# A change to a kernel

A Trainium2 kernel in raw Bass. Each change is traced through the code before it is run; then its result is given, and at the end why.

## The inputs

From the reference program:

~~~python
D_MODEL = 2048
BATCH = 1
SEQ = 256
DEPTH = 1
DEC_BATCH = 8
DEC_SEQ = 8
PAST_LEN = 2048
PAGE_SIZE = 128
MIX_WIDTH = D_MODEL
POOL_WIDTH = MIX_WIDTH // 2
POOL_WINDOWS = (2, 4, 8, 16)
POOL_GROUP = POOL_WIDTH // len(POOL_WINDOWS)
POOL_BUF = max(POOL_WINDOWS) - 1
RWKV_WIDTH = MIX_WIDTH - POOL_WIDTH
HEAD_DIM = 64
N_HEADS = RWKV_WIDTH // HEAD_DIM
DECAY_LORA = 64
AAA_LORA = 64
GATE_LORA = 160
SHIFT_WIDTH = 3 * RWKV_WIDTH + DECAY_LORA + AAA_LORA + GATE_LORA
PROJ_WIDTH = POOL_WIDTH + SHIFT_WIDTH
LNX_EPS = 64e-5
RMS_EPS = 1e-6
N_EXPERTS = 16
N_EXPERT_GROUPS = 4
EXPERTS_PER_GROUP = N_EXPERTS // N_EXPERT_GROUPS
TOP_K = 2
GROUP_SCORE_K = 2
D_EXPERT = D_MODEL // 2
MOE_BLOCK = 128
kernel_name = "hybrid_pool_rwkv7_moe_adaln_step"
~~~

The reference program's inputs, by name, type and shape:

~~~text
x_prompt: float32 [1, 256, 2048]
x_sample: float32 [8, 8, 2048]
state_wkv: float32 [1, 8, 16, 64, 64]
state_pool: float32 [1, 8, 15, 1024]
state_shift: float32 [1, 8, 3360]
c_prompt: float32 [1, 2048]
c_sample: float32 [8, 2048]
w_ada: float32 [1, 2048, 12288]
b_ada: float32 [1, 12288]
norm1_g: float32 [1, 2048]
norm2_g: float32 [1, 2048]
w_in: float32 [1, 2048, 4384]
w_pool: float32 [1, 4, 256, 256]
pool_scale: float32 [1, 1024]
mu_shift: float32 [1, 3360]
w0: float32 [1, 1024]
w2: float32 [1, 64, 1024]
a0: float32 [1, 1024]
a2: float32 [1, 64, 1024]
g2: float32 [1, 160, 1024]
k_k: float32 [1, 1024]
k_a: float32 [1, 1024]
r_k: float32 [1, 1024]
lnx_w: float32 [1, 1024]
lnx_b: float32 [1, 1024]
w_out: float32 [1, 2048, 2048]
w_router: float32 [2048, 16]
b_router: float32 [16]
w_gate: float32 [1, 16, 2048, 1024]
w_up: float32 [1, 16, 2048, 1024]
w_down: float32 [1, 16, 1024, 2048]
final_g: float32 [2048]
~~~

## The kernel

This version passes the check below. Parts that the changes do not touch are left out, as marked.

~~~python
from contextlib import ExitStack
import concourse.bass as bass
from concourse import mybir
from concourse.alu_op_type import AluOpType as ALU
ACT = mybir.ActivationFunctionType
AX = mybir.AxisListType
F32 = mybir.dt.float32
I32 = mybir.dt.int32
U32 = mybir.dt.uint32
P = 128
D = 2048
KT = D // P
NP_TOK, NB, NL = 256, 8, 8
T = NP_TOK + NB * NL
TILES = [(0, 128), (128, 128), (256, 64)]
NC9 = 1 + NB
# ... lines 17 to 19 left out
RW = 1024
HD = 64
PAIRS = RW // P
SH = 3 * RW + 64 + 64 + 160
PROJ = PW + SH
C = 64
NCH = T // C
EXT = BUF + NP_TOK
EXTS = BUF + NL
ZS = 1 + NL
ZW = 1 + NP_TOK + NB * ZS
# ... lines 31 to 37 left out
DECAY = 0.6065306597126334
K_MU, K_W0, K_A0, K_KK, K_KA, K_RK, K_LW, K_LB = 0, 3, 4, 5, 6, 7, 8, 9
# ... lines 40 to 42 left out
SH_A, SC_A, GT_A, SH_M, SC_M, GT_M = (k * KT for k in range(6))
def at(first, n=1):
    return slice(first, first + n) if isinstance(first, int) else bass.ds(first, n)
def earlier(eng, sem, turns, each=1):
    if not isinstance(turns, int) or turns > 0:
        eng.wait_ge(sem, turns * each)
class Order:
    def __init__(self, eng, sem, base=0):
        self.eng, self.sem, self.base, self.n = eng, sem, base, 0
    def did(self, ins):
        self.n += 1
        ins.then_inc(self.sem, 1)
        return ins
    def settle(self):
        self.eng.wait_ge(self.sem, self.base + self.n)
# ... lines 58 to 70 left out
def build(nc, A, O):
    ctx = ExitStack()
    with ctx:
# ... lines 74 to 80 left out
        PS = ctx.enter_context(nc.psum_tensor("PS", [P, 8, 512], F32))
        ident = sb("ident", [P, P])
        eps = sb("eps", [P, 2])
        PT = sb("PT", [P, P])
# ... lines 85 to 88 left out
        ring = sb("ring", [P, 6 * UNIT])
# ... lines 90 to 103 stand in the diff
        prep = ExitStack()
# ... lines 105 to 110 left out
        past_pe, past_ve, past_pool = (sem(n) for n in "past_pe past_ve past_pool".split())
# ... lines 112 to 119 left out
def phase_a(nc, A, O, sb, sem, sc, G):
    PS, ident, eps, PT, bT, adaT, silT = (G[k] for k in "PS ident eps PT bT adaT silT".split())
    hT, wbuf, abuf, sprevT, spT, onesb, onesd, asum = (G[k] for k in "hT wbuf abuf sprevT spT onesb onesd asum".split())
# ... lines 123 to 133 left out
        gs = G["gs"]
# ... lines 135 to 215 left out
            def turn(i):
                pe.wait_ge(ada_copied, i + 1)
                ada_turn(nc, PS[:, 3, :], asum, ident).then_inc(ada_mm, 1)
# ... lines 219 to 265 left out
            def ada_store(i):
                ve.wait_ge(ada_mm, i + 1)
                nc.vector.tensor_reduce(asum4[:, :, :], ada_parts(PS[:, 3, :]), AX.X, ALU.add).then_inc(ada_red, 1)
                ve.wait_ge(ada_red, i + 1)
                nc.vector.tensor_tensor(adaT[:, at(i * 4, 4), :], asum4[:, :, :],
                                        bT[:, at(i * 4, 4)].unsqueeze(2).broadcast_to([P, 4, NC9]),
                                        ALU.add).then_inc(ada_psum_free, 1)
# ... lines 273 to 321 left out
def modulate(nc, ve, o, hT, gs, sh, here=None, done=None):
    for k0 in range(0, KT, 4):
# ... lines 324 to 332 left out
        if done is not None:
            ve.sem_inc(done, 1)
def ext_prompt(e, k0=0, n=NP_TOK):
# ... lines 336 to 343 stand in the diff
    PS, ident, eps, PT, bT, adaT, silT, catT = (G[k] for k in "PS ident eps PT bT adaT silT catT".split())
    hT, wbuf, abuf, sprevT, spT, onesb, onesd, asum = (
        G[k] for k in "hT wbuf abuf sprevT spT onesb onesd asum".split())
    w_in, w_ada, ld_w = G["w_in"], G["w_ada"], G["ld_w"]
    past_pe, past_ve, past_pool = G["past_pe"], G["past_ve"], G["past_pool"]
    shift_out = G["shift_out"]
    W = [PS[:, 4 + b, :] for b in range(4)]
    with ExitStack() as es:
# ... lines 352 to 354 left out
        EW = EXT + NB * EXTS
        sraw, s0t, sfin, sout = (t(n, [P, NB, C]) for n in "sraw s0t sfin sout".split())
        ext, sa, sb_ = (x_[:, :, :].rearrange("p b i -> p (b i)")[:, 0:EW] for x_ in (sout, s0t, sfin))
# ... lines 358 to 361 left out
        late = t("late", [P, 2048])
# ... lines 363 to 373 stand in the diff
        lz, lzd = t("lz", [P, ZW]), bv
        w2a2, g2a, g2b = t("w2a2", [P, 2, P]), t("g2a", [P, P]), t("g2b", [P, P])
        pc, pomk = t("pc", [P, 10]), t("pomk", [P, 1])
# ... lines 377 to 382 stand in the diff
        ptok = bk[:, :, :, :].rearrange("p c x t -> p (c x t)")[:, 0:512]
# ... lines 384 to 392 stand in the diff
         ld_lora, ld_sraw, ld_a2) = s(
            "k_iota k_masks k_zero pre_mm pre_ev w_used pool_in pooled_ok t_pool2 t_pt ptok_ok ld_wp "
# ... lines 395 to 407 stand in the diff
        shrow = abuf[0:NC9].rearrange("p u k n -> p (u k n)")
# ... lines 409 to 415 left out
        UBASE = [len(range(j, NPRE, 3)) for j in range(3)]
        span = lambda b, n: PS[:, 4 + b:4 + b + (n + 511) // 512, :].rearrange("p b n -> p (b n)")[:, 0:n]
        half = [slice(C * h, C * h + C) for h in range(2)]
        cut = lambda x_: x_.rearrange("p (c t) -> p c t", t=C)
        def mix_out(act, g):
            act.wait_ge(t_pool, g + 1)
            for m_ in range(2):
                m = nc.scalar.activation(catT[:, 2 * g + m_, :], W[m_][:, 0:T], ACT.Copy,
                                         scale=PT[:, R_PS + 2 * g + m_:R_PS + 2 * g + m_ + 1])
            m.then_inc(mix_ev, 1)
        def masks(ve, o):
            ve.wait_ge(k_iota, 6)
            tt, ts = nc.vector.tensor_tensor, nc.vector.tensor_scalar
# ... lines 429 to 437 left out
            for n in range(6):
                o.settle()
                o.did(ts(mf[:, 0:C], mx[:, 0:C], float(2 ** n), None, ALU.is_ge))
                o.did(ts(mg[:, 0:C], mx[:, 0:C], float(2 ** (n + 1)), None, ALU.is_lt))
# ... lines 442 to 449 stand in the diff
                o.did(tt(lvl_n[:, n, :], mf[:, 0:C], mg[:, 0:C], ALU.mult))
# ... lines 451 to 458 left out
        def _(sp):
# ... lines 460 to 486 left out
            for dst, r0, nr in (("shift_p", 0, 1), ("shift_s", 1, NB)):
                sp.dma_start(O[dst][0], shrow[r0:r0 + nr, 0:SH]).then_inc(shift_out, 16)
        @block.gpsimd
        def _(pool):
# ... lines 491 to 494 left out
            for h in range(2):
# ... lines 496 to 507 stand in the diff
                nc.gpsimd.memset(rc[:, g, w - 1:], 1.0 / w)
# ... lines 509 to 513 left out
            nc.gpsimd.dma_start(g2b[0:32, :], A["g2"][0, P:160, 0:P]).then_inc(ld_lora, 16)
            nc.gpsimd.dma_start(g2a[:, :], A["g2"][0, 0:P, 0:P]).then_inc(ld_lora, 16)
            nc.gpsimd.dma_start(w2a2[0:64, 0, :], A["w2"][0, :, 0:P]).then_inc(ld_lora, 16)
            nc.gpsimd.dma_start(w2a2[64:P, 1, :], A["a2"][0, :, 0:P]).then_inc(ld_lora, 16)
            nc.gpsimd.dma_start(sraw[:, :, :], state_in[0:P]).then_inc(ld_sraw, 16)
            for hf in range(2):
                pool.wait_ge(ptok_ev, hf + 1)
                pool.dma_start(O["pool_p"][0, 0, :, 512 * hf:512 * hf + 512], ptok[C - BUF:C, :]).then_inc(out_p, 16)
                pool.dma_start(O["pool_s"][0, :, BUF - NL:BUF, 512 * hf:512 * hf + 512], ptok[C:P, :]).then_inc(out_p, 16)
# ... lines 523 to 529 stand in the diff
                o.did(nc.gpsimd.tensor_copy(inv[:, :, :], irep))
                for h, r in enumerate(half):
                    o.settle()
                    pool.sem_inc(past_pool, 1)
                    o.did(nc.gpsimd.tensor_copy(invt[r, :, h, :], irep[r]))
# ... lines 535 to 556 stand in the diff
                    nc.gpsimd.dma_start(g2b[0:32, :], A["g2"][0, P:160, at(n * P, P)]).then_inc(ld_lora, 16)
                    nc.gpsimd.dma_start(g2a[:, :], A["g2"][0, 0:P, at(n * P, P)]).then_inc(ld_lora, 16)
                    nc.gpsimd.dma_start(w2a2[0:64, 0, :], A["w2"][0, :, at(n * P, P)]).then_inc(ld_lora, 16)
                    nc.gpsimd.dma_start(w2a2[64:P, 1, :], A["a2"][0, :, at(n * P, P)]).then_inc(ld_lora, 16)
                    pool.wait_ge(t_s0, i + 1)
                    nc.gpsimd.dma_start(sraw[:, :, :], state_in[at(n * P, P)]).then_inc(ld_sraw, 16)
# ... lines 563 to 583 left out
            pool.wait_ge(out_w, 16 * 5 * PAIRS)
            pool.wait_ge(out_p, 16 * 5)
        @block.tensor
        def _(pe):
            def project(j, k, i):
# ... lines 589 to 595 stand in the diff
                if k == 0:
                    pe.wait_ge(G["s_wo"][j], 16)
                    pe.wait_ge(z_done, i + 1)
                elif k == KT - 2:
                    pe.wait_ge(fin, i)
# ... lines 601 to 639 left out
            def ada(i, ch, u):
                pe.wait_ge(ld_a2[u], 16 * (2 * i + ch + 1))
                if u == 0:
                    earlier(pe, a_red, 2 * i + ch)
                ada_half(nc, PS[:, 3, :], silT, abuf, u).then_inc(a_half, 1)
            def turn(i, ch):
                pe.wait_ge(a_cp, 2 * i + ch + 1)
                ada_turn(nc, PS[:, 3, :], asum, ident).then_inc(a_turn, 1)
            def pair(i, last):
                units = iter([(j, k) for j in (1, 0, 2) for k in range(KT - 1)] if last else
                             [(j, k) for j in (1, 0, 2) for k in range(KT)])
                def fill(n):
                    for _, (j, k) in zip(range(n), units):
                        if last:
                            mixed(j, k, i)
                        else:
                            project(j, k, i)
# ... lines 657 to 664 left out
                nc.tensor.matmul(W[2][:, 0:T], w2a2[:, 1, :], lwa[:, :], start=True, stop=True).then_inc(l_a, 1)
                earlier(pe, ln_ev, i, 2)
                nc.tensor.matmul(W[3][:, 0:T], g2a[:, :], lg1[:, :], start=True, stop=False)
                nc.tensor.matmul(W[3][:, 0:T], g2b[:, :], lg2[:, :], start=False, stop=True).then_inc(l_g, 1)
                ada(i, 0, 0)
                pe.wait_ge(sq_ok, i + 1)
                pe.wait_ge(s0_ev, i + 1)
# ... lines 672 to 697 stand in the diff
                m.then_inc(t_mm, 1)
                def each(bank, left, right, start, stop):
                    for c in range(NCH):
                        for h, r in enumerate(half):
                            m = nc.tensor.matmul(W[bank][r, c * C:(c + 1) * C], left(c, h), right(c, h),
                                                 start=(start and c == 0), stop=(stop and c == NCH - 1),
# ... lines 704 to 737 stand in the diff
                                             s0t[:, b, :], ra[:, 4, h, :, 8 * b:8 * b + 8],
# ... lines 739 to 742 left out
                for h, r in enumerate(half):
                    m = nc.tensor.matmul(W[2][r, 4 * C:5 * C], sgy[:, 1, :], ident[:, r], start=False, stop=False,
                                         skip_group_check=True)
                m.then_inc(t_g, 1)
# ... lines 747 to 753 stand in the diff
                    if c:
# ... lines 755 to 764 left out
                    for x_ in now:
                        for h, r in enumerate(half):
# ... lines 767 to 772 stand in the diff
                    for h, r in enumerate(half):
                        m = nc.tensor.matmul(W[1][r, 0:C], bkt[:, c, r], uv[:, c, r], start=True, stop=True,
                                             skip_group_check=True)
                    m.then_inc(t_st, 1)
                    for x_ in now:
                        for h, r in enumerate(half):
                            m = nc.tensor.matmul(W[3][r, x_ * C:(x_ + 1) * C], uv[:, x_, r], mm[:, x_, h, 0, :],
                                                 start=False, stop=(c == 3), skip_group_check=True)
# ... lines 781 to 793 stand in the diff
                nc.tensor.transpose(W[2][0:C, 0:P], st[:, :], ident[:, :])
# ... lines 795 to 806 stand in the diff
            pair(PAIRS - 1, True)
# ... lines 808 to 814 stand in the diff
                    m.then_inc(t_sh, 1)
# ... lines 816 to 820 left out
        def _(act):
# ... lines 822 to 839 left out
            nc.scalar.copy(ptok[:, :], W[2]).then_inc(ptok_ev, 1)
# ... lines 841 to 843 left out
            act.wait_ge(lzs_ok, 3)
# ... lines 845 to 850 stand in the diff
                    nc.scalar.copy(z3[:, j, 1 + NP_TOK:ZW].rearrange("p (b l) -> p b l", l=ZS)[:, :, 1:ZS],
                                   PS[:, j, NP_TOK:T].rearrange("p (b l) -> p b l", l=NL)).then_inc(z_ev, 1)
                act.wait_ge(t_s0, i + 1)
# ... lines 854 to 858 left out
                m.then_inc(s0_ev, 1)
                act.wait_ge(pc_ok, i + 1)
                act.wait_ge(l_q, i + 1)
                nc.scalar.activation(sg[:, :], W[1][:, 0:T], ACT.Sigmoid, bias=pc[:, K_W0:K_W0 + 1]).then_inc(lev, 1)
# ... lines 863 to 868 stand in the diff
                nc.scalar.activation(rn[:, :], rn[:, :], ACT.Exp, scale=-0.5).then_inc(ss_ev, 1)
# ... lines 870 to 899 stand in the diff
                    now = slice(0, 5, 4) if c == 0 else slice(c, c + 1)
                    act.wait_ge(t_g, 4 * i + c + 1)
# ... lines 902 to 917 stand in the diff
            pair(PAIRS - 1, True)
            act.wait_ge(t_sh, 1)
            nc.scalar.copy(shrow[:, 0:16 * P], PS[0:NC9, 3:7, :].rearrange("p b n -> p (b n)")).then_inc(sh_ev, 1)
# ... lines 921 to 924 left out
        def _(ve):
# ... lines 926 to 929 left out
            for q in range(8):
# ... lines 931 to 933 left out
                for n in range(g + 1):
                    dst, lo, d = (sa, sb_)[n % 2], 2 ** (n + 1) - 1, 2 ** n
# ... lines 936 to 951 left out
            for r, (q, n, dst) in enumerate(((8, P, lwa), (9, P, lg1), (10, 32, lg2))):
# ... lines 953 to 966 left out
                                                     op0=ALU.mult, op1=ALU.add))
# ... lines 968 to 981 stand in the diff
                    zc = z3[:, js, 1 + NP_TOK:ZW].rearrange("p j (b l) -> p j b l", l=ZS)
                    o.did(nc.vector.tensor_tensor(zd[:, js, NP_TOK:T].rearrange("p j (b l) -> p j b l", l=NL),
                                                  zc[:, :, :, 0:NL], zc[:, :, :, 1:ZS], ALU.subtract))
                    o.settle()
# ... lines 986 to 992 stand in the diff
                differ(slice(1, 2))
                shifted(1, zk[:, :])
                o.settle()
# ... lines 996 to 1033 stand in the diff
                    m = nc.vector.scalar_tensor_tensor(out=ra[r_, :, h, 1, :], in0=cut(kk[r_, :]), scalar=-1.0,
                                                       in1=cut(lame[r_, :]), op0=ALU.mult, op1=ALU.mult)
# ... lines 1036 to 1044 stand in the diff
                    return nc.vector.copy_predicated(dst, nc_, src)
                ve.wait_ge(t_mm, i + 1)
# ... lines 1047 to 1050 left out
                ve.sem_inc(abd_ok, 1)
                ve.wait_ge(rst, i + 1)
# ... lines 1053 to 1086 stand in the diff
                    nc.vector.tensor_copy(uv[0:C, now, 0:C], cut(W[0][:, 0:T])[0:C, now, :]).then_inc(u_ev, 1)
                    ve.wait_ge(t_st, 4 * i + c + 1)
# ... lines 1089 to 1094 left out
                    if c < 3:
                        ve.wait_ge(st_ok, 4 * i + c + 1)
# ... lines 1097 to 1115 stand in the diff
                o.did(nc.vector.tensor_tensor(yw[:, :], yw[:, :], cse[:, :], ALU.mult))
                o.settle()
                o.did(nc.vector.tensor_scalar(yw[:, :], yw[:, :], PT[:, at(8 * K_LW + i)], PT[:, at(8 * K_LB + i)],
                                              ALU.mult, ALU.add))
                o.settle()
                o.did(nc.vector.tensor_tensor(yw[:, :], yw[:, :], bv[:, :], ALU.add))
                o.settle()
                nc.vector.tensor_tensor(catT[:, at(i + 8), :], yw[:, :].unsqueeze(1), gg[:, :].unsqueeze(1), ALU.mult
                                        ).then_inc(fin, 1)
            def ada_store(i, ch, o, last):
                ve.wait_ge(a_turn, 2 * i + ch + 1)
                o.did(nc.vector.tensor_reduce(a4[:, :, :], ada_parts(PS[:, 3, :]), AX.X, ALU.add))
                o.settle()
                ve.sem_inc(a_red, 1)
                rows = at(32 + 4 * (2 * i + ch), 4)
                o.did(nc.vector.tensor_tensor(adaT[:, rows, :], a4[:, :, :],
                                              bT[:, rows].unsqueeze(2).broadcast_to([P, 4, NC9]), ALU.add))
            pair(0, False)
# ... lines 1134 to 1140 stand in the diff
    x2 = sb("x2", [P, 3, D])
# ... lines 1142 to 1161 left out
     x_ok, p2, w_own, sq_ok, f_own, fin_own) = (
# ... lines 1163 to 1177 left out
    mg = mt("mg", [P, KT, T])
# ... lines 1179 to 1667 left out
            def turned(b):
                ve.wait_ge(t_xt, b + 1)
                for q in range(2):
                    m = nc.vector.tensor_copy(xt[:, 8 * q:8 * q + 8, :].rearrange("p (h m) s -> p m h s", h=2),
                                              PS[:, 6 + q, :].rearrange("p (m h s) -> p m h s", m=4, h=2))
                m.then_inc(xt_ev, 1)
# ... lines 1674 to 1765 left out
def kernel(**inputs):
# ... lines 1767 to 1772 left out
    O = {n: nc.dram_tensor(f"out_{n}", shape, F32, kind="ExternalOutput").ap() for n, shape in OUTPUTS}
# ... lines 1774 to 1776 left out
~~~

## The check

Each version is built for the chip and then run in the instruction-level simulator with its race detector on. The run must end, and the outputs must be finite and agree with the reference within bounds. A version can fail by a data race, a semaphore race, a deadlock, NaN or inf, wrong values, a read of memory that it has not written, or a refusal by the build. The simulator fills memory that was never written with NaN and refuses most reads of bytes that still belong to an earlier tile.

## Change 1, to the kernel above

~~~diff
--- before.py
+++ after.py
@@ -90,14 +90,14 @@
         cut, taken = {}, 0
         for name, shape in (("hT", (KT, T)), ("abuf", (2, KT // 2, 512)), ("sprevT", (27, NB)), ("spT", (8, NB * BUF)),
                             ("asum", (512,)), ("onesb", (P,)), ("onesd", (P,)), ("gs", (KT, NC9)),
-                            ("zs", (NCH, C)), ("gs_", (NCH, C)), ("sgy", (2, C)), ("a4", (4, NC9))):
+                            ("mask_a", (NCH, C)), ("gs_", (NCH, C)), ("sgy", (2, C)), ("a4", (4, NC9))):
             size = 1
             for n in shape:
                 size *= n
             v, taken = ring[:, taken:taken + size], taken + size
             cut[name] = (v if len(shape) == 1 else v.rearrange("p (a b) -> p a b", a=shape[0]) if len(shape) == 2 else
                          v.rearrange("p (a b c) -> p a b c", a=shape[0], b=shape[1]))
-        hT, abuf, sprevT, spT, asum, onesb, onesd, gs, zs, gs_, sgy, a4 = cut.values()
+        hT, abuf, sprevT, spT, asum, onesb, onesd, gs, mask_a, gs_, sgy, a4 = cut.values()
         assert taken <= 4 * UNIT
         wo = ring[:, 4 * UNIT:6 * UNIT].rearrange("p (j k n) -> p j k n", j=4, k=KT)
         wbuf = wo[:, 0:3]
@@ -336,8 +336,8 @@
     return e[:, BUF + k0:BUF + k0 + n]
 def ext_sample(e, k0=BUF, n=NL):
     return e[:, EXT:EXT + NB * EXTS].rearrange("p (b l) -> p b l", l=EXTS)[:, :, k0:k0 + n]
-F_PREP, F_TOK, F_MM, F_LEVEL, F_G, F_U, F_ST, F_SCAN, F_END = 11, 3, 3, 1, 1, 1, 1, 4, 2
-N_DVE, N_POOL = 41, 10
+F_PREP, F_VT, F_TOK, F_Z, F_E, F_G, F_U, F_ST, F_Y, F_SCAN, F_END = 8, 2, 3, 2, 1, 1, 1, 1, 1, 4, 2
+N_DVE, N_POOL = 42, 8
 NPRE = 11
 LEVELS = 5
 def phase_b(nc, A, O, sb, sem, sc, G):
@@ -363,11 +363,10 @@
         wp = late[:, :].rearrange("p (g k n) -> p g k n", g=4, k=2)
         kk, rn, ka, k2, rk, bv, tb, yw = (t(n, [P, T]) for n in "kk rn ka k2 rk bv tb yw".split())
         plast = t("plast", [P, P])
-        mrow, mcol = t("mrow", [P, P], I32), t("mcol", [P, P], I32)
-        mx, mf, mg = t("mx", [P, P], I32), kk[:, 0:P], rn[:, 0:P]
+        mf, mg = kk[:, 0:P], rn[:, 0:P]
         mask_p, mask_s = t("mask_p", [P, P]), t("mask_s", [P, P])
-        lvl_t, lvl_n = t("lvl_t", [P, C], I32), t("lvl_n", [P, 6, C], I32)
-        mask_a, ident2 = t("mask_a", [P, NCH, C]), t("ident2", [P, C])
+        lvl_t, lvl_n = t("lvl_t", [P, 6, C], I32), t("lvl_n", [P, 6, C], I32)
+        ident2 = t("ident2", [P, C])
         bmask, bmask_i = t("bmask", [P, NB]), t("bmask_i", [P, NB], I32)
         rmask = t("rmask", [P, T])
         lwa, lg1, lg2 = t("lwa", [P, T]), t("lg1", [P, T]), t("lg2", [P, T])
@@ -377,6 +376,8 @@
         z3 = t("z3", [P, 3, ZW])
         zr, zk, vp = t("zr", [P, T]), t("zk", [P, T]), t("vp", [P, C + T])
         sg, aa, gg, cs, cse = (t(n, [P, T]) for n in "sg aa gg cs cse".split())
+        cx = ka
+        mrow, mcol, mx = (v[:, 0:P].bitcast(I32) for v in (cs, gg, sg))
         lam, ilam, lame = (t(n, [P, T]) for n in "lam ilam lame".split())
         ra = t("ra", [P, NCH, 2, 2, C])
         bk = t("bk", [P, NCH, 2, C])
@@ -384,9 +385,9 @@
         bkt = late[:, 1280:1920].rearrange("p (c j) -> p c j", c=NCH)
         uv = t("uv", [P, NCH, P])
         mm = late[:, 0:1280].rearrange("p (c h x t) -> p c h x t", c=NCH, h=2, x=2)
-        abd, invt = (t(n, [P, NCH, 2, C]) for n in "abd invt".split())
+        abd, invt, zbd = (t(n, [P, NCH, 2, C]) for n in "abd invt zbd".split())
         inv = t("inv", [P, NCH, C])
-        zs, gs_, sgy, a4 = (G[n] for n in "zs gs_ sgy a4".split())
+        mask_a, gs_, sgy, a4 = (G[n] for n in "mask_a gs_ sgy a4".split())
         st, stl, pout = late[:, 1920:1984], late[:, 1984:2048], t("pout", [C, P])
         zlast = t("zlast", [P, 27, NC9])
         (k_iota, k_masks, k_zero, pre_mm, pre_ev, w_used, pool_in, pooled_ok, t_pool, t_pt, ptok_ok, ld_wp,
@@ -395,13 +396,13 @@
             "ld_lora ld_sraw ld_a2")
         ld_a2 = [ld_a2, sem("ld_a3", sc)]
         wu, h_ok, n_own, ln_ev, ssm_ok = s("wu0 wu1 wu2"), *s("h_ok n_own ln_ev ssm_ok")
-        (t_s0, s0_ev, l_q, l_a, l_g, lev, z_ev, z_done, pc_ok, t_ss, sq_ok, ss_ev, t_bs, rk_ok, bs_ev, bk_ok, bk2_ok,
-         ra_ok, t_tok, tok_ev, t_mm, mm_ev, mm2_ev, abd_ok, rst, t_z, z_cp, t_e, t_t, inv_ok, bd_ok, a_half,
+        (t_s0, s0_ev, l_q, l_a, l_g, lev, z_ev, z_done, pc_ok, t_ss, sq_ok, ss_ev, t_bs, rk_ok, bs_ev, bk_ok,
+         t_vt, vt_ev, t_et, mm0_ev, zl_ok, ra_ok, t_tok, tok_ev, t_mm, mm_ev, mm2_ev, abd_ok, rst, t_z, z_cp, t_e, inv_ok, bd_ok, a_half,
          a_cp, a_turn, a_red, t_sg, sg_ev, t_g, g_ev, t_u, u_ev, u_ev2, t_st, st_ok, t_y, uvx_ok, t_sf, sf_ok, t_so,
          so_ev, yt_ev, t_mn, yc_ok, t_vr, vr_ev, fin, cs_ok, cse_ok, e_ok, k2_ok, out_w, a_own, v_own, p_own, t_sh,
          sh_ev, out_p, mix_ev, ptok_ev, ext_ok, ext_used, lzs_ok, lora_ok) = s(
-            "t_s0 s0_ev l_q l_a l_g lev z_ev z_done pc_ok t_ss sq_ok ss_ev t_bs rk_ok bs_ev bk_ok bk2_ok "
-            "ra_ok t_tok tok_ev t_mm mm_ev mm2_ev abd_ok rst t_z z_cp t_e t_t inv_ok bd_ok a_half "
+            "t_s0 s0_ev l_q l_a l_g lev z_ev z_done pc_ok t_ss sq_ok ss_ev t_bs rk_ok bs_ev bk_ok "
+            "t_vt vt_ev t_et mm0_ev zl_ok ra_ok t_tok tok_ev t_mm mm_ev mm2_ev abd_ok rst t_z z_cp t_e inv_ok bd_ok a_half "
             "a_cp a_turn a_red t_sg sg_ev t_g g_ev t_u u_ev u_ev2 t_st st_ok t_y uvx_ok t_sf sf_ok t_so "
             "so_ev yt_ev t_mn yc_ok t_vr vr_ev fin cs_ok cse_ok e_ok k2_ok out_w a_own v_own p_own t_sh "
             "sh_ev out_p mix_ev ptok_ev ext_ok ext_used lzs_ok lora_ok")
@@ -442,8 +443,8 @@
                 o.settle()
                 o.did(tt(mf[:, 0:C], mf[:, 0:C], mg[:, 0:C], ALU.mult))
                 o.settle()
+                o.did(tt(lvl_t[:, n, :], mf[:, 0:C], mask_p[:, C:P], ALU.mult))
                 if n == 0:
-                    o.did(tt(lvl_t[:, :], mf[:, 0:C], mask_p[:, C:P], ALU.mult))
                     o.did(nc.vector.tensor_copy(mask_a[:, 4, :], mask_s[:, C:P]))
                 o.did(ts(mg[:, 0:C], mask_p[:, 0:C], -1.0, 1.0, ALU.mult, ALU.add))
                 o.settle()
@@ -496,12 +497,12 @@
                 nc.gpsimd.iota(bmask_i[64 * h:64 * h + 64, :], pattern=[[-8, NB]], base=0,
                                channel_multiplier=1).then_inc(k_iota, 1)
             pool.wait_ge(k_iota, 6)
-            for x_ in (ext, rmask, ra, abd, invt, uv, vp, z3, lz, g2b, lg2, w2a2, zlast):
+            for x_ in (ext, rmask, ra, abd, invt, zbd, uv, vp, z3, lz, g2b, lg2, w2a2, zlast):
                 nc.gpsimd.memset(x_ if x_ is ext else x_[:], 1.0 if x_ is rmask else 0.0).then_inc(p_own, 1)
-            pool.wait_ge(p_own, 13)
+            pool.wait_ge(p_own, 14)
             for r in half:
                 nc.gpsimd.tensor_copy(ident2[r, :], ident[r, r]).then_inc(p_own, 1)
-                pool.wait_ge(p_own, 14 + (r is half[1]))
+                pool.wait_ge(p_own, 15 + (r is half[1]))
             nc.gpsimd.memset(rmask[:, 0:NP_TOK:C], 0.0)
             nc.gpsimd.memset(rmask[:, NP_TOK:T:NL], 0.0)
             for g, w in enumerate(WIN):
@@ -523,7 +524,7 @@
                 pool.wait_ge(out_p, 16 * (3 + 2 * hf))
                 pool.sem_inc(ptok_ok, 1)
             def pair(i, last):
-                o = Order(pool, p_own, 15 + i * N_POOL)
+                o = Order(pool, p_own, 16 + i * N_POOL)
                 earlier(pool, t_y, i)
                 pool.sem_inc(past_pool, 1)
                 irep = ident2[:, :].unsqueeze(1).broadcast_to([P, NCH, C])
@@ -535,22 +536,15 @@
                     o.did(nc.gpsimd.memset(uv[r, :, r], 0.0))
                 o.settle()
                 pool.sem_inc(rst, 1)
-                pool.wait_ge(cs_ok, i + 1)
-                earlier(pool, fin, i)
-                nc.gpsimd.tensor_tensor(cse[:, :], cs[:, :], sg[:, :], ALU.subtract).then_inc(cse_ok, 1)
                 pool.wait_ge(lev, 3 * i + 2)
                 pool.sem_inc(past_pool, 1)
                 o.did(nc.gpsimd.tensor_scalar(ka[:, :], aa[:, :], pc[:, K_KA:K_KA + 1], pomk[:, 0:1], ALU.mult, ALU.add))
                 o.settle()
-                pool.wait_ge(z_done, i + 1)
+                pool.wait_ge(sq_ok, i + 1)
                 nc.gpsimd.tensor_tensor(k2[:, :], zk[:, :], ka[:, :], ALU.mult).then_inc(k2_ok, 1)
                 pool.wait_ge(k2_ok, i + 1)
-                pool.wait_ge(e_ok, 3 * i + 1)
-                earlier(pool, t_sf, i)
-                for h, r in enumerate(half):
-                    o.did(nc.gpsimd.tensor_tensor(bk[r, :, 1 - h, :], cut(k2[r, :]), cut(ilam[r, :]), ALU.mult))
-                    o.settle()
-                pool.sem_inc(bk2_ok, 1)
+                pool.wait_ge(cs_ok, i + 1)
+                nc.gpsimd.tensor_tensor(cx[:, :], cs[:, :], sg[:, :], ALU.subtract).then_inc(cse_ok, 1)
                 if not last:
                     n = i + 1
                     pool.wait_ge(l_g, i + 1)
@@ -589,7 +583,9 @@
                 if k == 0:
                     pe.wait_ge(ld_w[j], WBASE[j] + 16 * (i + 2))
                     pe.wait_ge(z_done, i + 1)
-                m = nc.tensor.matmul(PS[:, j, 0:T], wbuf[:, j, k, :], hT[:, k, :], start=(k == 0), stop=(k == KT - 1))
+                for r in half:
+                    m = nc.tensor.matmul(PS[r, j, 0:T], wbuf[:, j, k, r], hT[:, k, :], start=(k == 0),
+                                         stop=(k == KT - 1), skip_group_check=True)
                 if k == KT - 1:
                     m.then_inc(wu[j], 1)
             def mixed(j, k, i):
@@ -672,26 +668,26 @@
                 nc.tensor.matmul(W[0][:, 0:T], onesb[:, :], tb[:, :], start=True, stop=True).then_inc(t_ss, 1)
                 ada(i, 0, 1)
                 fill(F_PREP)
-                pe.wait_ge(rk_ok, i + 1)
-                pe.wait_ge(lev, 3 * i + 1)
-                nc.tensor.matmul(W[1][:, 0:T], onesb[:, :], rk[:, :], start=True, stop=True).then_inc(t_bs, 1)
                 pe.wait_ge(z_done, i + 1)
-                pe.wait_ge(ssm_ok, i + 1)
                 pe.wait_ge(lev, 3 * i + 3)
                 for c in range(NCH):
-                    dst = W[0][:, c * P:(c + 1) * P] if c < 4 else W[3][:, P:2 * P]
-                    nc.tensor.transpose(dst, vp[:, c * C:c * C + P], ident[:, :])
+                    dst = W[1][:, c * P:(c + 1) * P] if c < 4 else W[3][:, P:2 * P]
+                    m = nc.tensor.transpose(dst, vp[:, c * C:c * C + P], ident[:, :])
+                m.then_inc(t_vt, 1)
+                fill(F_VT)
+                pe.wait_ge(vt_ev, i + 1)
                 pe.wait_ge(bk_ok, i + 1)
-                pe.wait_ge(bk2_ok, i + 1)
                 for c in range(NCH):
                     dst = W[2][:, c * P:(c + 1) * P] if c < 4 else W[3][:, 0:P]
                     m = nc.tensor.transpose(dst, bk[:, c].rearrange("p x t -> p (x t)"), ident[:, :])
                 m.then_inc(t_tok, 1)
                 fill(F_TOK)
-                pe.wait_ge(tok_ev, i + 1)
+                turn(i, 0)
+                pe.wait_ge(ssm_ok, i + 1)
                 pe.wait_ge(ra_ok, i + 1)
-                pe.wait_ge(bs_ev, i + 1)
                 for c in range(NCH):
+                    if c == 4:
+                        pe.wait_ge(tok_ev, i + 1)
                     m = nc.tensor.matmul(W[c // 2][:, (c % 2) * 256:(c % 2) * 256 + 256],
                                          bk[:, c].rearrange("p x t -> p (x t)"),
                                          ra[:, c].rearrange("p h x t -> p (h x t)"), start=True, stop=True)
@@ -704,34 +700,24 @@
                                                  skip_group_check=True)
                     return m
                 each(3, lambda c, h: ra[:, c, h, 1, :], lambda c, h: bk[:, c, h, :], True, True).then_inc(t_z, 1)
-                fill(F_MM)
-                def turned():
-                    pe.sem_inc(past_pe, 1)
-                    for c in range(NCH):
-                        m = nc.tensor.transpose(W[c // 4][0:C, (c % 4) * P:(c % 4 + 1) * P], inv[:, c, :], ident[:, :])
-                    m.then_inc(t_t, 1)
+                ada(i, 1, 0)
                 for n in range(1, LEVELS + 1):
-                    pe.wait_ge(inv_ok, 6 * i + n)
+                    pe.wait_ge(inv_ok, 5 * i + n)
                     if n == 1:
                         pe.wait_ge(abd_ok, i + 1)
-                    else:
-                        pe.wait_ge(mm_ev, i + 1)
-                        turned()
                     each(3, lambda c, h: abd[:, c, h, :], lambda c, h: inv[:, c, :], True, True).then_inc(t_z, 1)
-                    if n == 1:
-                        fill(F_LEVEL)
-                    elif n == 2:
-                        turn(i, 0)
-                    elif n <= 4:
-                        ada(i, 1, n - 3)
+                    fill(F_Z)
                     pe.wait_ge(z_cp, 5 * i + n)
                     pe.wait_ge(bd_ok, 6 * i + n)
                     if n == 1:
                         pe.wait_ge(mm2_ev, i + 1)
-                    each(2, lambda c, h: invt[:, c, h, :], lambda c, h: zs[:, c, :], True, True).then_inc(t_e, 1)
-                    fill(F_LEVEL)
-                pe.wait_ge(inv_ok, 6 * i + 6)
-                turned()
+                    if n < LEVELS:
+                        each(2, lambda c, h: invt[:, c, h, :], lambda c, h: zbd[:, c, h, :], True, True).then_inc(t_e, 1)
+                    if n == 1:
+                        pe.wait_ge(mm0_ev, i + 1)
+                    each(0, lambda c, h: zbd[:, c, h, :], lambda c, h: invt[:, c, h, :], True, True).then_inc(t_et, 1)
+                    fill(F_E)
+                pe.wait_ge(mm_ev, i + 1)
                 for b in range(NB):
                     for h, r in enumerate(half):
                         m = nc.tensor.matmul(W[3][r, 0:P].rearrange("p (x t) -> p x t", x=2)[:, :, 8 * b:8 * b + 8],
@@ -747,7 +733,7 @@
                 for h, r in enumerate(half):
                     nc.tensor.matmul(W[3][r, 4 * C:5 * C], ident[:, r], sgy[:, 0, :], start=True, stop=False,
                                      skip_group_check=True)
-                turn(i, 1)
+                ada(i, 1, 1)
                 pe.wait_ge(bd_ok, 6 * i + 6)
                 for c in range(4):
                     now = (0, 4) if c == 0 else (c,)
@@ -767,6 +753,9 @@
                             m = nc.tensor.matmul(W[0][r, x_ * C:(x_ + 1) * C], invt[:, x_, h, :], gs_[:, x_, :],
                                                  start=(c == 0 and x_ == 0), stop=(c == 3), skip_group_check=True)
                     m.then_inc(t_u, 1)
+                    if c == 3:
+                        pe.wait_ge(rk_ok, i + 1)
+                        nc.tensor.matmul(W[2][:, 0:T], onesb[:, :], rk[:, :], start=True, stop=True).then_inc(t_bs, 1)
                     fill(F_U)
                     pe.wait_ge(u_ev, 4 * i + c + 1)
                     pe.wait_ge(u_ev2, 4 * i + c + 1)
@@ -781,13 +770,21 @@
                     if c < 3:
                         fill(F_ST)
                 m.then_inc(t_y, 1)
+                fill(F_Y)
+                turn(i, 1)
                 pe.wait_ge(uvx_ok, i + 1)
                 pe.sem_inc(past_pe, 1)
                 for h, r in enumerate(half):
                     m = nc.tensor.matmul(W[0][r, :], bkt[:, 4, r], uvx[:, h].rearrange("p b i -> p (b i)"),
                                          start=True, stop=True, skip_group_check=True)
                 m.then_inc(t_sf, 1)
+                pe.wait_ge(yt_ev, i + 1)
+                nc.tensor.matmul(W[3][:, 0:T], onesd[:, :], yw[:, :], start=True, stop=True).then_inc(t_mn, 1)
                 fill(F_SCAN)
+                pe.wait_ge(yc_ok, i + 1)
+                nc.tensor.matmul(W[3][:, 0:T], onesd[:, :], tb[:, :], start=True, stop=True).then_inc(t_vr, 1)
+                fill(F_END)
+                pe.wait_ge(bs_ev, i + 1)
                 pe.wait_ge(st_ok, 4 * i + 4)
                 pe.wait_ge(sf_ok, i + 1)
                 pe.sem_inc(past_pe, 1)
@@ -795,12 +792,7 @@
                 for q in range(4):
                     m = nc.tensor.transpose(W[1][:, q * P:(q + 1) * P], sfin[:, 2 * q:2 * q + 2, :], ident[:, :])
                 m.then_inc(t_so, 1)
-                fill(F_END)
-                pe.wait_ge(yt_ev, i + 1)
-                nc.tensor.matmul(W[0][:, 0:T], onesd[:, :], yw[:, :], start=True, stop=True).then_inc(t_mn, 1)
                 fill(KT * 3)
-                pe.wait_ge(yc_ok, i + 1)
-                nc.tensor.matmul(W[3][:, 0:T], onesd[:, :], tb[:, :], start=True, stop=True).then_inc(t_vr, 1)
             pair(0, False)
             with pe.Fori(1, PAIRS - 1) as i:
                 pair(i, False)
@@ -808,7 +800,7 @@
             pe.wait_ge(yc_ok, PAIRS)
             pe.wait_ge(so_ev, 2 * PAIRS)
             pe.wait_ge(a_red, 2 * PAIRS)
-            pe.wait_ge(z_done, PAIRS)
+            pe.wait_ge(zl_ok, PAIRS)
             for j in range(27):
                 n, r = min(P, SH - j * P), j % 16
                 if j == 16:
@@ -845,6 +837,7 @@
             nc.scalar.activation(lg1[:, :], lg1[:, :], ACT.Sigmoid)
             nc.scalar.activation(lg2[0:32, :], lg2[0:32, :], ACT.Sigmoid).then_inc(lora_ok, 1)
             def pair(i, last):
+                earlier(act, zl_ok, i)
                 for j in (1, 0, 2):
                     act.wait_ge(wu[j], UBASE[j] + 1 + i)
                     nc.scalar.copy(z3[:, j, 1:1 + NP_TOK], PS[:, j, 0:NP_TOK])
@@ -863,6 +856,9 @@
                 act.wait_ge(l_a, i + 1)
                 nc.scalar.activation(aa[:, :], W[2][:, 0:T], ACT.Sigmoid, bias=pc[:, K_A0:K_A0 + 1]).then_inc(lev, 1)
                 nc.scalar.preload_act_table_set("natural_log_exp_and_others")
+                act.wait_ge(l_g, i + 1)
+                earlier(act, fin, i)
+                nc.scalar.copy(gg[:, :], W[3][:, 0:T]).then_inc(lev, 1)
                 act.wait_ge(ssm_ok, i + 1)
                 nc.scalar.activation(rn[:, :], rn[:, :], ACT.Ln).then_inc(ln_ev, 1)
                 act.wait_ge(ln_ev, 2 * i + 1)
@@ -870,30 +866,24 @@
                 act.wait_ge(cs_ok, i + 1)
                 nc.scalar.activation(ilam[:, :], cs[:, :], ACT.Exp, scale=DECAY).then_inc(e_ok, 1)
                 nc.scalar.activation(lam[:, :], cs[:, :], ACT.Exp, scale=-DECAY).then_inc(e_ok, 1)
-                act.wait_ge(l_g, i + 1)
-                earlier(act, fin, i)
-                nc.scalar.copy(gg[:, :], W[3][:, 0:T]).then_inc(lev, 1)
                 act.wait_ge(cse_ok, i + 1)
-                nc.scalar.activation(lame[:, :], cse[:, :], ACT.Exp, scale=-DECAY).then_inc(e_ok, 1)
-                act.wait_ge(t_tok, i + 1)
-                nc.scalar.copy(bkt[:, :, :].rearrange("p c j -> p (c j)"), span(2, 5 * P))
+                nc.scalar.activation(lame[:, :], cx[:, :], ACT.Exp, scale=-DECAY).then_inc(e_ok, 1)
+                act.wait_ge(t_vt, i + 1)
                 for h, r in enumerate(half):
                     v = half[1 - h]
-                    nc.scalar.copy(uv[v, 0:4, r], W[0].rearrange("p (c j) -> p c j", j=P)[v, :, r])
+                    nc.scalar.copy(uv[v, 0:4, r], W[1].rearrange("p (c j) -> p c j", j=P)[v, :, r])
                     m = nc.scalar.copy(uv[v, 4, r], W[3][v, P + C * h:P + C * h + C])
-                m.then_inc(tok_ev, 1)
-                def a_copy(ch):
-                    act.wait_ge(a_half, 4 * i + 2 * ch + 2)
-                    if ch == 0:
-                        earlier(act, a_turn, i, 2)
-                    else:
-                        act.wait_ge(a_turn, 2 * i + 1)
-                    nc.scalar.copy(asum[:, :], PS[:, 3, :]).then_inc(a_cp, 1)
+                m.then_inc(vt_ev, 1)
+                act.wait_ge(a_half, 4 * i + 2)
+                earlier(act, a_turn, i, 2)
+                nc.scalar.copy(asum[:, :], PS[:, 3, :]).then_inc(a_cp, 1)
+                act.wait_ge(t_tok, i + 1)
+                nc.scalar.copy(bkt[:, :, :].rearrange("p c j -> p (c j)"), span(2, 5 * P)).then_inc(tok_ev, 1)
                 for n in range(1, LEVELS + 1):
                     act.wait_ge(t_z, 6 * i + n + 1)
-                    nc.scalar.copy(zs[:, :, :].rearrange("p c t -> p (c t)"), W[3][:, 0:T]).then_inc(z_cp, 1)
-                    if n in (1, 4):
-                        a_copy(n // 4)
+                    for h, r in enumerate(half):
+                        m = nc.scalar.copy(zbd[r, :, h, :], cut(W[3][r, 0:T]))
+                    m.then_inc(z_cp, 1)
                 act.wait_ge(t_sg, i + 1)
                 nc.scalar.copy(sgy[:, :, :].rearrange("p x t -> p (x t)"), W[3][:, 0:P]).then_inc(sg_ev, 1)
                 for c in range(4):
@@ -902,16 +892,22 @@
                     nc.scalar.copy(gs_[:, now, :], cut(W[2][:, 0:T])[:, now, :]).then_inc(g_ev, 1)
                     act.wait_ge(t_u, 4 * i + c + 1)
                     nc.scalar.copy(uv[half[1], now, half[1]], cut(W[0][:, 0:T])[half[1], now, :]).then_inc(u_ev2, 1)
+                    if c == 1:
+                        act.wait_ge(a_half, 4 * i + 4)
+                        act.wait_ge(a_turn, 2 * i + 1)
+                        nc.scalar.copy(asum[:, :], PS[:, 3, :]).then_inc(a_cp, 1)
                 act.wait_ge(t_y, i + 1)
                 nc.scalar.copy(yw[:, :], W[3][:, 0:T]).then_inc(yt_ev, 1)
+                act.wait_ge(t_vr, i + 1)
+                nc.scalar.activation(cse[:, :], W[3][:, 0:T], ACT.Ln, bias=eps[:, 1:2]).then_inc(ln_ev, 1)
+                act.wait_ge(ln_ev, 2 * i + 2)
+                nc.scalar.activation(cse[:, :], cse[:, :], ACT.Exp, scale=-0.5).then_inc(vr_ev, 1)
                 act.wait_ge(t_so, i + 1)
                 earlier(act, out_w, i, 80)
                 nc.scalar.copy(pout[:, :], W[2][0:C, 0:P]).then_inc(so_ev, 1)
                 nc.scalar.copy(sout[:, :, :].rearrange("p b j -> p (b j)"), W[1]).then_inc(so_ev, 1)
-                act.wait_ge(t_vr, i + 1)
-                nc.scalar.activation(cse[:, :], W[3][:, 0:T], ACT.Ln, bias=eps[:, 1:2]).then_inc(ln_ev, 1)
-                act.wait_ge(ln_ev, 2 * i + 2)
-                nc.scalar.activation(cse[:, :], cse[:, :], ACT.Exp, scale=-0.5).then_inc(vr_ev, 1)
+                if not last:
+                    nc.scalar.preload_act_table_set("sigmoid_and_others")
             pair(0, False)
             with act.Fori(1, PAIRS - 1) as i:
                 pair(i, False)
@@ -968,14 +964,16 @@
                 o.settle()
                 ve.sem_inc(pre_ev, 1)
                 ve.sem_inc(lzs_ok, 1)
+            def first(i, o):
+                for j in range(3):
+                    zc = z3[:, j, 1 + NP_TOK:ZW].rearrange("p (b l) -> p b l", l=ZS)
+                    o.did(nc.vector.tensor_copy(zc[:, :, 0].unsqueeze(1), sprevT[:, at(i + 8 * j), :]))
+            first(0, o)
+            o.settle()
             base = o.n
             def pair(i, last):
                 o = Order(ve, v_own, base + i * N_DVE)
                 o.did(nc.vector.tensor_copy(pc[:, :].unsqueeze(2), PT[:, 0:80].rearrange("p (k q) -> p k q", q=8)[:, :, at(i)]))
-                def first(j):
-                    ve.wait_ge(wu[j], UBASE[j] + 1 + i)
-                    zc = z3[:, j, 1 + NP_TOK:ZW].rearrange("p (b l) -> p b l", l=ZS)
-                    o.did(nc.vector.tensor_copy(zc[:, :, 0].unsqueeze(1), sprevT[:, at(i + 8 * j), :]))
                 def differ(js):
                     o.did(nc.vector.tensor_tensor(zd[:, js, 0:NP_TOK], z3[:, js, 0:NP_TOK], z3[:, js, 1:1 + NP_TOK],
                                                   ALU.subtract))
@@ -986,7 +984,6 @@
                 def shifted(j, dst, r=slice(0, P)):
                     o.did(nc.vector.scalar_tensor_tensor(out=dst, in0=zd[r, j, :], scalar=pc[r, K_MU + j:K_MU + j + 1],
                                                          in1=PS[r, j, 0:T], op0=ALU.mult, op1=ALU.add))
-                first(1)
                 o.settle()
                 nc.vector.tensor_scalar(pomk[:, :], pc[:, K_KA:K_KA + 1], -1.0, 1.0, ALU.mult, ALU.add).then_inc(pc_ok, 1)
                 ve.wait_ge(z_ev, 3 * i + 1)
@@ -996,38 +993,31 @@
                 o.did(nc.vector.tensor_scalar(kk[:, :], zk[:, :], pc[:, K_KK:K_KK + 1], None, ALU.mult))
                 o.settle()
                 nc.vector.tensor_tensor(tb[:, :], kk[:, :], kk[:, :], ALU.mult).then_inc(sq_ok, 1)
-                first(0)
-                first(2)
                 ve.wait_ge(z_ev, 3 * i + 3)
-                o.settle()
                 differ(slice(0, 3, 2))
                 shifted(0, zr[:, :])
                 shifted(2, vp[0:C, C:C + T], half[0])
                 shifted(2, vp[C:P, 0:T], half[1])
-                for j in range(3):
-                    o.did(nc.vector.tensor_copy(zlast[:, at(i + 8 * j), :], z3[:, j, NP_TOK:ZW:ZS].unsqueeze(1)))
                 o.settle()
                 ve.sem_inc(z_done, 1)
+                ve.wait_ge(t_ss, i + 1)
+                nc.vector.tensor_scalar(rn[:, :], W[0][:, 0:T], 1e-24, None, ALU.max).then_inc(ssm_ok, 1)
                 ve.wait_ge(lev, 3 * i + 1)
                 nc.vector.tensor_tensor_scan(cs[:, :], rmask[:, :], sg[:, :], 0.0, ALU.mult, ALU.add).then_inc(cs_ok, 1)
-                ve.wait_ge(t_ss, i + 1)
-                nc.vector.tensor_scalar(rn[:, :], W[0][:, 0:T], 1e-24, None, ALU.max).then_inc(ssm_ok, 1)
-                if not isinstance(i, int) or i:
-                    norm(i - 1)
-                ve.wait_ge(k2_ok, i + 1)
-                nc.vector.scalar_tensor_tensor(out=rk[:, :], in0=zr[:, :], scalar=pc[:, K_RK:K_RK + 1], in1=k2[:, :],
-                                               op0=ALU.mult, op1=ALU.mult).then_inc(rk_ok, 1)
                 ve.wait_ge(ss_ev, i + 1)
                 o.did(nc.vector.tensor_tensor(kk[:, :], kk[:, :], rn[:, :], ALU.mult))
                 o.settle()
                 o.did(nc.vector.tensor_tensor(tb[:, :], kk[:, :], aa[:, :], ALU.mult))
                 o.settle()
-                ve.wait_ge(e_ok, 3 * i + 3)
+                ve.wait_ge(k2_ok, i + 1)
+                ve.wait_ge(e_ok, 3 * i + 1)
                 for h, r in enumerate(half):
+                    o.did(nc.vector.tensor_tensor(bk[r, :, 1 - h, :], cut(k2[r, :]), cut(ilam[r, :]), ALU.mult))
                     m = nc.vector.tensor_tensor(bk[r, :, h, :], cut(tb[r, :]), cut(ilam[r, :]), ALU.mult)
                     if h == 0:
                         o.did(m)
                 m.then_inc(bk_ok, 1)
+                ve.wait_ge(e_ok, 3 * i + 3)
                 for h in range(2):
                     r_ = slice(C * h, C * h + C)
                     o.did(nc.vector.tensor_tensor(ra[r_, :, h, 0, :], cut(zr[r_, :]), cut(lam[r_, :]), ALU.mult))
@@ -1036,9 +1026,7 @@
                     if h == 0:
                         o.did(m)
                 m.then_inc(ra_ok, 1)
-                ve.wait_ge(t_bs, i + 1)
-                o.did(nc.vector.tensor_tensor(bv[0:C, :], W[1][0:C, 0:T], vp[0:C, C:C + T], ALU.mult))
-                nc.vector.tensor_tensor(bv[C:P, :], W[1][C:P, 0:T], vp[C:P, 0:T], ALU.mult).then_inc(bs_ev, 1)
+                ada_store(i, 0, o, last)
                 def put(dst, mask, src):
                     ve.sem_inc(past_ve, 1)
                     nc_ = mask.unsqueeze(1).broadcast_to([mask.shape[0], NCH, C])
@@ -1053,34 +1041,38 @@
                 ve.wait_ge(t_z, 6 * i + 1)
                 put(inv[:, :, :], lvl_n[:, 0, :], cut(W[3][:, 0:T])).then_inc(inv_ok, 1)
                 for h, r in enumerate(half):
-                    m = put(invt[r, :, h, :], lvl_t[r, :], abd[r, :, h, :])
+                    m = put(invt[r, :, h, :], lvl_t[r, 0, :], abd[r, :, h, :])
                     if h == 0:
                         o.did(m)
                 m.then_inc(bd_ok, 1)
-                def spread(n):
-                    ve.wait_ge(t_t, 5 * i + n)
-                    for h, r in enumerate(half):
-                        m = nc.vector.tensor_copy(invt[r, :, h, :],
-                                                  span(0, 5 * P).rearrange("p (c j) -> p c j", j=P)[0:C, :, r])
-                        if h == 0:
-                            o.did(m)
-                    m.then_inc(bd_ok, 1)
                 def masked(b, mask, n):
                     return nc.vector.tensor_tensor(
                         mm[:, 2 * b:2 * b + n].rearrange("p c h x t -> p (c h) (x t)"),
                         W[b][:, 0:256 * n].rearrange("p (g n) -> p g n", n=P),
                         mask[:, :].unsqueeze(1).broadcast_to([P, 2 * n, P]), ALU.mult)
                 masked(2, mask_s, 1).then_inc(mm2_ev, 1)
-                o.did(masked(0, mask_p, 2))
-                masked(1, mask_p, 2).then_inc(mm_ev, 1)
+                masked(0, mask_p, 2).then_inc(mm0_ev, 1)
                 for n in range(1, LEVELS + 1):
-                    if n >= 2:
-                        spread(n - 1)
-                    ve.wait_ge(t_e, 5 * i + n)
-                    put(inv[:, :, :], lvl_n[:, n, :], cut(W[2][:, 0:T])).then_inc(inv_ok, 1)
-                    if n == 2:
-                        ada_store(i, 0, o, last)
-                spread(5)
+                    if n < LEVELS:
+                        ve.wait_ge(t_e, 4 * i + n)
+                        put(inv[:, :, :], lvl_n[:, n, :], cut(W[2][:, 0:T])).then_inc(inv_ok, 1)
+                    ve.wait_ge(t_et, 5 * i + n)
+                    for h, r in enumerate(half):
+                        m = put(invt[r, :, h, :], lvl_t[r, n, :], cut(W[0][r, 0:T]))
+                        if h == 0:
+                            o.did(m)
+                    m.then_inc(bd_ok, 1)
+                    if n == 1:
+                        masked(1, mask_p, 2).then_inc(mm_ev, 1)
+                    elif n == 3:
+                        for j in range(3):
+                            o.did(nc.vector.tensor_copy(zlast[:, at(i + 8 * j), :], z3[:, j, NP_TOK:ZW:ZS].unsqueeze(1)))
+                        o.settle()
+                        ve.sem_inc(zl_ok, 1)
+                        if not last:
+                            first(i + 1, o)
+                nc.vector.scalar_tensor_tensor(out=rk[:, :], in0=zr[:, :], scalar=pc[:, K_RK:K_RK + 1], in1=k2[:, :],
+                                               op0=ALU.mult, op1=ALU.mult).then_inc(rk_ok, 1)
                 for c in range(4):
                     now = slice(0, 5, 4) if c == 0 else slice(c, c + 1)
                     ve.wait_ge(t_u, 4 * i + c + 1)
@@ -1097,19 +1089,22 @@
                         o.did(nc.vector.tensor_scalar(stl[:, :], st[:, :], lam[:, C * c + 2 * C - 1:C * c + 2 * C],
                                                       None, ALU.mult))
                         o.settle()
+                ve.wait_ge(t_bs, i + 1)
+                o.did(nc.vector.tensor_tensor(bv[0:C, :], W[2][0:C, 0:T], vp[0:C, C:C + T], ALU.mult))
+                nc.vector.tensor_tensor(bv[C:P, :], W[2][C:P, 0:T], vp[C:P, 0:T], ALU.mult).then_inc(bs_ev, 1)
                 ada_store(i, 1, o, last)
                 ve.wait_ge(t_sf, i + 1)
                 earlier(ve, so_ev, i, 2)
                 o.did(nc.vector.tensor_tensor(sfin[:, :, :], W[0].rearrange("p (b j) -> p b j", j=C), s0t[:, :, :], ALU.add))
-                o.settle()
+                ve.wait_ge(t_mn, i + 1)
+                o.did(nc.vector.tensor_tensor(yw[:, :], yw[:, :], W[3][:, 0:T], ALU.subtract))
+                o.settle()
+                nc.vector.tensor_tensor(tb[:, :], yw[:, :], yw[:, :], ALU.mult).then_inc(yc_ok, 1)
                 nc.vector.tensor_tensor(sfin[:, :, :], sfin[:, :, :],
                                         lam[:, NP_TOK + NL - 1:T:NL].unsqueeze(2).broadcast_to([P, NB, C]), ALU.mult
                                         ).then_inc(sf_ok, 1)
-                ve.wait_ge(t_mn, i + 1)
-                o.did(nc.vector.tensor_tensor(yw[:, :], yw[:, :], W[0][:, 0:T], ALU.subtract))
-                o.settle()
-                nc.vector.tensor_tensor(tb[:, :], yw[:, :], yw[:, :], ALU.mult).then_inc(yc_ok, 1)
-                assert o.n == N_DVE, o.n
+                norm(i)
+                assert o.n == N_DVE - (3 if last else 0), o.n
             def norm(i):
                 o = Order(ve, n_own, 3 * i)
                 ve.wait_ge(vr_ev, i + 1)
@@ -1134,7 +1129,6 @@
             with ve.Fori(1, PAIRS - 1) as i:
                 pair(i, False)
             pair(PAIRS - 1, True)
-            norm(PAIRS - 1)
 def phase_mix(nc, A, O, sb, sem, G):
     PS, ident, eps, PT, adaT, catT, ring, wo, w_out, s_wo, past_pe, past_pool, ld_w = (
         G[k] for k in "PS ident eps PT adaT catT ring wo w_out s_wo past_pe past_pool ld_w".split())
~~~

### Trace

1. The hunks in order.
- Ring cut: `zs` becomes `mask_a`, same shape `(NCH, C)`.
- Constants: new fill counts, `N_DVE` 41 to 42, `N_POOL` 10 to 8.
- Tiles: `mrow`, `mcol`, `mx` become int32 views of `cs`, `gg`, `sg`; `lvl_t` gets 6 levels; `zbd` is new; `cx = ka`.
- Semaphores: `bk2_ok`, `t_t` go; `t_vt vt_ev t_et mm0_ev zl_ok` come.
- `masks`: `lvl_t[:, n, :]` at every level.
- Pool: one more memset, `bk` writes removed, `cx` after `k2`.
- PE: `project` split in halves; V transposes into W[1]/W[3]; level loop builds `invt` directly through W[0]; `t_bs` into W[2]; mean and variance in W[3].
- ACT: `gg` earlier, `zbd` copies, `asum` copies moved, variance before `so_ev`.
- DVE: `first` and `zlast` moved, `bk` whole, `norm(i)` at the pair's end.

2. Names and space. The semaphore tuple and string agree word for word: `bk_ok t_vt vt_ev t_et mm0_ev zl_ok ra_ok`, then `t_e inv_ok bd_ok`. SBUF change per partition: minus 1536 (three index tiles), minus 1280 (`mask_a`), plus 1280 (`lvl_t`), plus 2560 (`zbd`): 1024 bytes. The total cannot be formed. How `G` receives the cut names is left out.

3. Are the index views overwritten while `masks` reads them? ACT writes `sg` only after `pc_ok`, which DVE raises in pair 0 behind its preamble; `gg` follows `sg` on ACT; `cs` is DVE's own and follows `lev`. Each sits behind the mask work if `masks` runs in the preamble, whose call is left out. In the level loop, `lvl_t` reads `mf` after a settle, and the next trip opens with `o.settle()` before rewriting `mf`.

4. Counts. DVE: `first` minus 3 plus 3, `spread` minus 5, the `invt` puts plus 5, `masked(0)` minus 1, the extra `bk` plus 2. That is plus 1, so 42. In the last pair `first` is skipped, hence `N_DVE - 3`. Pool: two `bk` dids go, 10 to 8. Pool start: 14 memsets plus 2 copies is 16, and `Order(pool, p_own, 16 + ...)` agrees.

5. Level counters, pair i. `inv_ok`: 1 put plus n=1..4, so 5 per pair; PE waits `5*i + n`, n=1..5. `bd_ok`: 1 plus 5, waits `6*i + n` and `6*i + 6`. `t_e` 4, `t_et` 5, `t_z` 6, `z_cp` 5. For i=0, n=5 PE needs `inv_ok` 5, given by DVE's n=4 put, which needs `t_e` 4. For i=3, n=1: `inv_ok` 16, `bd_ok` 19, `t_et` 16, all reached. No cycle appears.

6. Do banks collide in the levels? W[0] at n=1 waits `mm0_ev`; at n=2 `bd_ok` `6*i+2` shows DVE's read of W[0] ended. W[2] is guarded by `mm2_ev`, then `inv_ok`. W[3]: the first Z is read by DVE (`inv_ok` `5*i+1`), later ones by ACT (`z_cp`). W[1] stays for `masked(1)`, and PE waits `mm_ev` before the following work. After n=5, `bd_ok` `6*i+6` guards W[0] before the scan.

7. Is `zbd` safe and initialised? Pool memsets it whole, so the off-diagonal blocks that PE contracts over are 0; ACT fills `zbd[r, :, h, :]`. ACT's n+1 copy waits a `t_z` that PE issues after trip n's `each(0, ...)`; the Trainium skill's TensorE page states that MATMULs start and complete in program order. That protects the old data.

8. Is the algebra right? `each(2)` gives invt.T times z, i.e. inv·z; `each(0)` gives z.T times invt, its transpose. The `lvl_t` mask takes the same `mf` level with the triangle that level 0 already used for `invt`. The copy at n=5 feeds only `invt`, and the printed scan reads `invt` alone.

9. Early PE part. V goes to W[1] and W[3][P:2P] after `lev` `3*i+3`, so `sg` and `gg` have left those banks. K/B goes to W[2] and W[3][0:P] after `vt_ev`. The score matmuls reach W[2] at c=4 only after `tok_ev`; W[0] waits `ssm_ok`. `gg` waits `fin` i, which `norm(i-1)` gives at the end of the previous DVE pair; `l_g` itself waits `ln_ev` 2i. Nothing circular.

10. `bk` shares bytes with `ptok`, whose stores Pool awaits. DVE now writes all of `bk` behind `k2_ok`, and Pool issues `k2` after its `out_p` waits. `cx` in `ka` follows `k2_ok`; the next `ka` follows `lev` `3*(i+1)+2`, behind ACT's `lame` in FIFO order. `k2` is read late by `rk`; Pool's next write awaits `sq_ok` of the next pair, after `rk` on DVE.

11. z3. ACT's new copies wait `zl_ok` i. `first(i+1)` writes columns 257, 266, ...; `zlast` reads 256, 265, ...; `differ` has settled before `z_done`. The next pair's first settle covers `first`. In pair 0, `first(0, o)` is followed by a settle; its order behind Pool's z3 memset rests on preamble waits left out. PE's tail now waits `zl_ok`.

12. Ada bank 3: halves, `a_cp` 2i+1, `turn`, `a_red` 2i+1, then `ada(i, 1, 0)`, `ada(i, 1, 1)`, ACT's copy at c=1 (`a_half` 4i+4), `turn(i, 1)`, store. DVE's first store needs `turn(i, 0)`, which needs only `bk_ok` and `vt_ev` earlier. The second lies after `t_y` and before `t_mn`'s consumer; PE issues `turn(i, 1)` first. It drains.

13. Tail of the pair. `t_bs` overwrites W[2] at c=3 after the gs_ copy that the U matmul consumed (its `g_ev` wait is in left-out lines); `bs_ev` precedes the `st` transpose. W[3]: `yt_ev`, `t_mn`, DVE subtract, settle, `yc_ok`, `t_vr`, ACT Ln. `sfin`'s second multiply lies after a settle. `bv`'s second half has no own wait before `norm`, but `yc_ok` from later DVE work and `vr_ev` stand between, on a strict FIFO engine. W[0] is freed by `sf_ok` before the next pair.

14. `project` in halves: partitions 0-63 and 64-127 are different quadrants, so each `start` clears only its own bits, by the skill's PSUM page. `wu` is raised on the last matmul.

15. Forecast. No fault was met. The riskiest new access is the direct `invt` update from W[0] while PE goes on; `pe.wait_ge(bd_ok, 6 * i + n)` closes it. What remains is the left-out preamble and the SP loop. The version is expected to pass.

Verdict before the run: it passes the check (chance of passing: 80 in 100).

### Result

The version passed the check.

## Why change 1 passed

A near version deadlocked:

~~~text
DeadlockException: Deadlock detected!
simulate(): machine quiescent with 49 timeline(s) still parked — deadlock:
  core 0 I-1257: parked on SemWait { wait: SyncWait { sync_type: semaphore, id: 204, ant_name: Some("a_red"), wait_mode: sem_ge_imm, wait_value: Some(1), wait_reg: None }, receive_overhead_ns: 29 }
  core 0 I-2743: parked on SemWait { wait: SyncWait { sync_type: semaphore, id: 196, ant_name: Some("t_z"), wait_mode: sem_ge_imm, wait_value: Some(2), wait_reg: None }, receive_overhead_ns: 8 }
[cut]
~~~

From that version to this one (the hunks that bear on the fault; one other is left out):

~~~diff
--- before.py
+++ after.py
@@ -683,4 +683,5 @@
                 m.then_inc(t_tok, 1)
                 fill(F_TOK)
+                turn(i, 0)
                 pe.wait_ge(ssm_ok, i + 1)
                 pe.wait_ge(ra_ok, i + 1)
@@ -706,8 +707,5 @@
                         pe.wait_ge(abd_ok, i + 1)
                     each(3, lambda c, h: abd[:, c, h, :], lambda c, h: inv[:, c, :], True, True).then_inc(t_z, 1)
-                    if n == 2:
-                        turn(i, 0)
-                    else:
-                        fill(F_Z)
+                    fill(F_Z)
                     pe.wait_ge(z_cp, 5 * i + n)
                     pe.wait_ge(bd_ok, 6 * i + n)
@@ -877,13 +875,9 @@
                     m = nc.scalar.copy(uv[v, 4, r], W[3][v, P + C * h:P + C * h + C])
                 m.then_inc(vt_ev, 1)
+                act.wait_ge(a_half, 4 * i + 2)
+                earlier(act, a_turn, i, 2)
+                nc.scalar.copy(asum[:, :], PS[:, 3, :]).then_inc(a_cp, 1)
                 act.wait_ge(t_tok, i + 1)
                 nc.scalar.copy(bkt[:, :, :].rearrange("p c j -> p (c j)"), span(2, 5 * P)).then_inc(tok_ev, 1)
-                def a_copy(ch):
-                    act.wait_ge(a_half, 4 * i + 2 * ch + 2)
-                    if ch == 0:
-                        earlier(act, a_turn, i, 2)
-                    else:
-                        act.wait_ge(a_turn, 2 * i + 1)
-                    nc.scalar.copy(asum[:, :], PS[:, 3, :]).then_inc(a_cp, 1)
                 for n in range(1, LEVELS + 1):
                     act.wait_ge(t_z, 6 * i + n + 1)
@@ -891,6 +885,4 @@
                         m = nc.scalar.copy(zbd[r, :, h, :], cut(W[3][r, 0:T]))
                     m.then_inc(z_cp, 1)
-                    if n == 1:
-                        a_copy(0)
                 act.wait_ge(t_sg, i + 1)
                 nc.scalar.copy(sgy[:, :, :].rearrange("p x t -> p (x t)"), W[3][:, 0:P]).then_inc(sg_ev, 1)
@@ -1033,4 +1027,5 @@
                         o.did(m)
                 m.then_inc(ra_ok, 1)
+                ada_store(i, 0, o, last)
                 def put(dst, mask, src):
                     ve.sem_inc(past_ve, 1)
@@ -1070,6 +1065,4 @@
                     if n == 1:
                         masked(1, mask_p, 2).then_inc(mm_ev, 1)
-                    elif n == 2:
-                        ada_store(i, 0, o, last)
                     elif n == 3:
                         for j in range(3):
~~~

The order that could most easily break is bank 3's. `ada(i, 1, 0)` now stands ahead of the level loop and, with `u == 0`, waits `a_red` at 2i+1. `ada_store(i, 0, o, last)` raises that value. It needs `a_turn` from `turn(i, 0)`, which needs `a_cp` from ACT's `asum` copy.

Here all three come first. ACT copies after `vt_ev`, on `a_half` 4i+2. PE issues `turn(i, 0)` after `fill(F_TOK)`. DVE stores after `ra_ok`, before its `t_mm` wait. None needs a `t_z` of the same pair.

The near version had the turn at `if n == 2:` inside PE's loop, the store at `elif n == 2:`, and `a_copy(0)` after ACT's first level copy. For i = 0 PE waited for `a_red` 1 in front of its first looped `t_z`. ACT waited for `t_z` 2 in front of the copy that the turn and store need. The message shows those two waits, `a_red` at 1 and `t_z` at 2. It names no engine, but by the code PE is the waiter on `a_red` and ACT the waiter on `t_z` 2.

The rule comes from the code: a producer must be reachable without passing its consumer's wait on the same queue.

On a chip. No chip run of this version is shown, and a pass in the simulator leaves that open.

The trace in hindsight. The forecast was right. Step 12 decided it: its order of copy, turn, `a_red` 2i+1, then `ada(i, 1, 0)` is the one that holds, although step 15 ranked `invt` as the riskiest place instead. One claim there is false: "needs only `bk_ok` and `vt_ev` earlier". `turn(i, 0)` itself waits `a_cp` 2i+1, and PE has also passed `z_done` i+1 and `lev` 3i+3. That `a_cp` leg is half of the near version's cycle.

The recounts of 42 and 8 dids, 16 Pool starts, 1024 bytes and 16/19/16 at i = 3 agree. Steps 3, 11 and 13 rested partly on left-out lines (the `masks` call, preamble waits, `g_ev`); the pass settles those in the simulator only.

To carry over. When work with a semaphore wait moves earlier on one queue, trace every producer of the awaited value across the other queues, and check that none of them stands behind something this queue issues only after the wait.
